# A change to a kernel

A Trainium2 kernel in Tile. Each change is traced through the code before it is run; then its result is given, and at the end why.

## The inputs

From the reference program:

~~~python
D_MODEL = 1024
BATCH = 1
SEQ = 512
DEPTH = 2
N_EVEN = (DEPTH + 1) // 2
N_ODD = DEPTH // 2
NORM_EPS = 1e-6
S5_WIDTH = D_MODEL // 2
S5_GROUP = 16
S5_GROUPS = S5_WIDTH // S5_GROUP
S5_STATE = 64
S5_DT_MIN = 1e-3
S5_DT_MAX = 1e-1
HG_WIDTH = D_MODEL // 2
HG_HEADS = 4
HG_KDIM = HG_WIDTH // HG_HEADS
HG_VDIM = HG_WIDTH // HG_HEADS
HG_CHUNK = 64
IN0_COLS = S5_WIDTH + 2 * HG_HEADS * HG_KDIM + 2 * HG_WIDTH
ATT_HEAD_DIM = 64
ATT_HEADS_PER_GROUP = 8
ATT_BRANCHES = ((128, 1), (512, 4), (2048, 16))
N_BRANCH = len(ATT_BRANCHES)
ATT_BLOCK = 128
ATT_GROUP_WIDTH = ATT_HEADS_PER_GROUP * ATT_HEAD_DIM
IN1_COLS = 3 * N_BRANCH * ATT_GROUP_WIDTH
ROT_DIM = ATT_HEAD_DIM // 4
ROPE_THETA = 500000.0
D_FF = 2816
CONV_W = 3
kernel_name = "hybrid_s5_hgrn2_dilated_convffn"
~~~

The reference program's inputs, by name, type and shape:

~~~text
x: float32 [1, 512, 1024]
positions: int32 [1, 512]
norm_mix: float32 [2, 1024]
norm_ffn: float32 [2, 1024]
norm_final: float32 [1024]
mix_w_in: float32 [1, 1024, 2560]
mix_w_out: float32 [1, 1024, 1024]
s5_A_re: float32 [1, 32, 64]
s5_A_im: float32 [1, 32, 64]
s5_log_dt: float32 [1, 32]
s5_B_re: float32 [1, 32, 64, 16]
s5_B_im: float32 [1, 32, 64, 16]
s5_C_re: float32 [1, 32, 16, 64]
s5_C_im: float32 [1, 32, 16, 64]
s5_D: float32 [1, 32, 16]
s5_glu_w: float32 [1, 512, 512]
s5_glu_b: float32 [1, 512]
hgrn_gamma: float32 [2, 512]
hgrn_norm: float32 [1, 512]
att_w_qkv: float32 [1, 1024, 4608]
att_w_o: float32 [1, 512, 1024]
ffn_w_in: float32 [2, 1024, 5632]
ffn_conv_w: float32 [2, 3, 5632]
ffn_conv_b: float32 [2, 5632]
ffn_w_out: float32 [2, 2816, 1024]
~~~

## The kernel

This version passes the check below. Parts that the changes do not touch are left out, as marked.

~~~python
import math
from contextlib import ExitStack
import numpy as np
import concourse.bass as bass
import concourse.tile as tile
from concourse import mybir
F32 = mybir.dt.float32
F32R = mybir.dt.float32r
I32 = mybir.dt.int32
AF = mybir.ActivationFunctionType
OP = mybir.AluOpType
D = 1024
T = 512
KD = 8
FF = 2816
NF = FF // 128
EPS = 1e-6
PI = math.pi
INV2PI = 1.0 / (2.0 * PI)
MAGIC = 12582912.0
C1 = 6.28125
C2 = 2.0 * PI - C1
TURN_HI = float(np.float32(INV2PI))
TURN_LO = INV2PI - TURN_HI
TWOPI = 6.283185
NEG = -1e30
BF = mybir.dt.bfloat16
LN2A = 0.693359375
LN2B = math.log(2.0) - LN2A
def _const():
# ... lines 31 to 40 left out
    for l in range(5):
        B = 1 << l
# ... lines 43 to 57 left out
MASK, COFF, CONST = _const()
NC1 = COFF["ident"][1]
class Weights:
    def __init__(self, k, ap, unit, first=0):
        self.k, self.ap, self.unit = k, ap, unit
        self.n = ap.shape[1] // unit
        self.per = max(1, 2048 // unit)
        self.at = 0
        self.stage, self.left, self.i = None, 0, 0
        self.first = first
    def load(self):
        k, u = self.k, self.unit
        n = 1 if self.at < self.first else min(self.per, self.n - self.at)
        self.stage, self.left, self.i = k.wst.tile([128, 2048], F32, name="stg"), n, 0
        k.nc.sync.dma_start(self.stage[:, :n * u], self.ap[:, self.at * u:(self.at + n) * u])
    def next(self):
        k, nc, u = self.k, self.k.nc, self.unit
        if self.left == 0:
            self.load()
        s = self.stage[:, self.i * u:(self.i + 1) * u]
        self.i, self.left = self.i + 1, self.left - 1
        hi = k.wsp.tile([128, 1024], F32R, name="whi")
        lo = k.wsp.tile([128, 1024], F32R, name="wlo")
        nc.scalar.activation(hi[:, :u], s, AF.Copy)
        nc.vector.tensor_tensor(lo[:, :u], s, hi[:, :u].bitcast(F32), op=OP.subtract)
        self.at += 1
        return hi, lo
class Chains:
    def __init__(self):
        self.live = []
    def add(self, chain):
        self.live.append(chain)
    def step(self):
        for c in list(self.live):
            if next(c, self) is self:
                self.live.remove(c)
    def drain(self):
        while self.live:
            self.step()
class Kernel:
    def __init__(self, tc, a, out, dbg=None, stop=None):
        self.tc, self.nc, self.a, self.out = tc, tc.nc, a, out
        self.dbg = dbg or (lambda *x: None)
        self.stop = stop
    def run(self):
        tc, nc = self.tc, self.nc
        with ExitStack() as ctx:
            P = lambda name, bufs=1, **kw: ctx.enter_context(tc.tile_pool(name=name, bufs=bufs, **kw))
# ... lines 106 to 111 left out
            self.cst = self.cp.tile([128, CONST.shape[1]], F32, name="cst")
            for name, (u, v) in COFF.items():
                setattr(self, name, self.cst[:, u:v])
            self.gn = self.cp.tile([128, 5, KD], F32, name="gn")
            nc.sync.dma_start(self.gn, self.a["gn"])
            self.s5a = self.cp.tile([128, 3, 32], F32, name="s5a")
            nc.scalar.dma_start(self.s5a, self.a["s5a"])
            nc.scalar.dma_start(self.cst[:, :NC1], self.a["cst"][:, :NC1])
            self.ones = self.cp.tile([128, 128], F32, name="ones")
# ... lines 121 to 128 left out
            self.final()
    def mm3(self, pt, sh, sl, mh, ml, first, last):
        mm = self.nc.tensor.matmul
        mm(pt, sh, mh, start=first, stop=False)
        mm(pt, sl, mh, start=False, stop=False)
        mm(pt, sh, ml, start=False, stop=last)
    def split(self, hi, lo, x, hi_out=None, lo_out=None):
        nc = self.nc
        nc.scalar.activation(hi, x, AF.Copy)
        nc.vector.tensor_tensor(lo, x, hi.bitcast(F32), op=OP.subtract)
    def accbank(self):
        return self.acc.tile([128, T], F32, name="pt")
    def auxbank(self):
        return self.aux.tile([128, T], F32, name="px")
    def rsqrt(self, y, x, pool, n):
        V = self.nc.vector
        t = pool.tile([128, n], F32, name="rqt")
        i = pool.tile([128, n], I32, name="rqi")
        V.tensor_scalar(i, x.bitcast(I32), -0.5, 1597463007.0, op0=OP.mult, op1=OP.add)
        g = i.bitcast(F32)
        for s in range(3):
            V.scalar_tensor_tensor(t, g, -0.5, g, op0=OP.mult, op1=OP.mult)
            V.tensor_tensor(t, t, x, op=OP.mult)
            V.scalar_tensor_tensor(y, t, 1.5, g, op0=OP.add, op1=OP.mult)
            g = y
    def norm(self, gi, split=True):
        self.ngi, self.nsplit = gi, split
        if split:
            self.xh = self.xp.tile([128, KD, T], F32R, name="xh")
            self.xl = self.xp.tile([128, KD, T], F32R, name="xl")
        else:
            self.hg = self.xp.tile([128, KD, T], F32, name="xh")
        self.ss = [self.xp.tile([128, T], F32, name=f"ss{i}") for i in range(2)]
    def norm_add(self, i, x, first=False):
# ... lines 163 to 168 left out
        sq = ss if i < 2 else self.xp.tile([128, T], F32, name=f"sq{i % 2}")
# ... lines 170 to 177 left out
    def rms_cols(self, classes=False):
        nc, ss = self.nc, self.ss
        n = 8 if classes else 4
        pn = self.auxbank()
        for b in range(n):
            for i in range(2):
                x = ss[i][:, 128 * b:128 * b + 128] if b < 4 else ss[i].rearrange("p (i r) -> p r i", r=4)[:, b - 4]
                nc.tensor.matmul(pn[:, b:b + 1], x, self.meanw, start=(i == 0), stop=(i == 1))
        rc = self.xp.tile([128, 8], F32, name="rc")
        ms = self.xp.tile([128, 8], F32, name="ms")
        nc.vector.tensor_scalar(ms[:, :n], pn[:, :n], EPS, None, op0=OP.add)
        self.rsqrt(rc[:, :n], ms[:, :n], self.xp, n)
        return rc
    def rms_rows(self, rc, copy=True):
        nc = self.nc
        pb = self.auxbank()
        for b in range(4):
            nc.tensor.transpose(pb[:, 128 * b:128 * b + 128], rc[:, b:b + 1].to_broadcast([128, 128]), self.ident)
        if not copy:
            return pb
        rs = self.xp.tile([128, T], F32, name="rs")
        nc.scalar.activation(rs, pb, AF.Copy)
        return rs
    def proj(self, w):
        xh, xl = self.xh, self.xl
        hi, lo = w.next()
        pt = self.accbank()
        for q in range(KD):
            b = slice(128 * q, 128 * q + 128)
            self.mm3(pt, hi[:, b], lo[:, b], xh[:, q], xl[:, q], q == 0, q == KD - 1)
        return pt
    def turns(self, r, x, tmp):
        V = self.nc.vector
        V.tensor_scalar(tmp, x, INV2PI, MAGIC, op0=OP.mult, op1=OP.add)
        V.tensor_scalar(tmp, tmp, -MAGIC, None, op0=OP.add)
        V.scalar_tensor_tensor(r, tmp, -C1, x, op0=OP.mult, op1=OP.add)
        V.scalar_tensor_tensor(r, tmp, -C2, r, op0=OP.mult, op1=OP.add)
        V.tensor_scalar(tmp, r, TURN_HI, None, op0=OP.mult)
        V.scalar_tensor_tensor(r, r, TURN_LO, tmp, op0=OP.mult, op1=OP.add)
        V.tensor_scalar(r, r, 0.5, -0.5, op0=OP.min, op1=OP.max)
    def frac(self, eng, x, tmp):
        eng.tensor_scalar(tmp, x, MAGIC, -MAGIC, op0=OP.add, op1=OP.add)
        eng.tensor_tensor(x, x, tmp, op=OP.subtract)
    def sincos(self, s, c, r, scale=TWOPI):
        A = self.nc.scalar
        A.activation(s, r, AF.Sin, scale=scale)
        A.activation(c, r, AF.Sin, scale=0.5 * TWOPI)
        A.activation(c, c, AF.Square)
        A.activation(c, c, AF.Copy, scale=-2.0, bias=1.0)
    def exp(self, out, x, pool, n):
        V = self.nc.vector
        t = lambda name, d=F32: pool.tile([128, n], d, name=name)
# ... lines 230 to 238 left out
        V.tensor_scalar(k, k, 127.0, 0.0, op0=OP.add, op1=OP.max)
        V.tensor_scalar(e, k, 8388608.0, None, op0=OP.mult)
        V.scalar_tensor_tensor(out, p, 1.0, e.bitcast(F32), op0=OP.add, op1=OP.mult)
    def layer0(self):
        tc, nc, a = self.tc, self.nc, self.a
        with ExitStack() as ctx:
            P = lambda name, bufs=1, **kw: ctx.enter_context(tc.tile_pool(name=name, bufs=bufs, **kw))
# ... lines 246 to 248 left out
            x = self.big.tile([128, KD, T], F32, name="H")
# ... lines 250 to 270 left out
            self.u = self.w1.tile([128, 4, T], F32, name="u")
            self.gate = [self.w1.tile([128, T], F32, name=f"gg{h}") for h in range(4)]
            self.v = self.w1.tile([128, 4, T], F32, name="v")
            ch = Chains()
            def gate(h):
                gg = self.gate[h]
                nc.vector.tensor_tensor(gg, self.proj(w), rs, op=OP.mult)
                nc.scalar.activation(gg, gg, AF.Silu)
            with tc.tile_pool(name="s50", bufs=2) as self.s5p, tc.tile_pool(name="s51", bufs=1) as self.s51:
# ... lines 280 to 297 left out
            with tc.tile_pool(name="mo", bufs=1) as mo:
                self.mh = mo.tile([128, KD, T], F32R, name="mh")
                self.ml = mo.tile([128, KD, T], F32R, name="ml")
                with tc.tile_pool(name="hg0", bufs=2) as self.hgp, tc.tile_pool(name="hg1", bufs=1) as self.hg1:
# ... lines 302 to 310 left out
                    self.h = h = self.big.tile([128, KD, T], F32, name="H")
# ... lines 312 to 318 left out
    def tmp(self):
        return self.wk.tile([128, T], F32, name="b", bufs=self.nb)
    def hgrn_small(self):
        nc, w1 = self.nc, self.hg1
        V = nc.vector
        t = lambda name, *s: w1.tile([128, *s], F32, name=name)
# ... lines 325 to 341 left out
        nc, xh, xl, rc = self.nc, self.xh, self.xl, self.rc
        pv = [self.accbank() for _ in range(4)]
# ... lines 344 to 355 left out
    def hgrn_head(self, h, pf, pq, rs):
        nc, wk = self.nc, self.hgp
        V, PL, mm = nc.vector, nc.gpsimd, nc.tensor.matmul
        t = lambda name, *s: wk.tile([128, *s], F32, name=name)
        f, k, q, Q, F = (t(n, T) for n in ("hf", "hk", "hq", "hQ", "hF"))
        V.tensor_tensor(f, pf, rs, op=OP.mult)
# ... lines 362 to 364 left out
        V.tensor_tensor(q, pq, rs, op=OP.mult)
        nc.scalar.activation(q, q, AF.Silu)
        V.tensor_tensor(Q, q, f, op=OP.mult)
# ... lines 368 to 381 left out
        for l in range(9):
            B = 1 << l
# ... lines 384 to 443 left out
        pt = self.auxbank()
# ... lines 445 to 447 left out
        gg = self.gate[h]
        V.scalar_tensor_tensor(gg, pt, self.hng[:, h:h + 1], gg, op0=OP.mult, op1=OP.mult)
        self.split(self.mh[:, 4 + h], self.ml[:, 4 + h], gg)
    def hgrn_inner(self, h, s1, m):
        nc = self.nc
        V = nc.vector
        V.tensor_tensor(m, s1, self.hmask[:, None, :].to_broadcast([128, 4, 112]), op=OP.mult)
        for l in range(5):
            B = 1 << l
            d = m[:, :, 80:112].rearrange("p c (n two b) -> p c n two b", two=2, b=B)[:, :, :, 1]
            V.tensor_tensor(d, d, m[:, :, 16 * l:16 * l + 16].rearrange("p c (n b) -> p c n b", b=B), op=OP.add)
        for s in range(4):
            r = slice(32 * s, 32 * s + 32)
            nc.gpsimd.tensor_copy(self.attd[h % 2][r, :, r], m[r, :, 80:112])
    def glu(self):
        nc = self.nc
        z = self.big.tile([128, KD, T], F32R, name="H")
        for i in range(4):
            self.split(z[:, i], z[:, 4 + i], self.u[:, i])
        gb = self.w1.tile([128, 4], F32, name="glub")
        nc.scalar.dma_start(gb, self.a["glub"])
        w = Weights(self, self.a["w_glu"], 512)
        for m in range(4):
            hi, lo = w.next()
            pt = self.accbank()
            for q in range(4):
                b = slice(128 * q, 128 * q + 128)
                self.mm3(pt, hi[:, b], lo[:, b], z[:, q], z[:, 4 + q], q == 0, q == 3)
            sg = self.tmp()
            nc.scalar.activation(sg, pt, AF.Sigmoid, bias=gb[:, m:m + 1])
            nc.vector.tensor_tensor(sg, sg, self.u[:, m], op=OP.mult)
            im = sg.rearrange("p (i m) -> p m i", i=8)
            nat = lambda x: x[:, m].rearrange("p (m i) -> p m i", i=8)
            self.split(nat(self.mh), nat(self.ml), im)
            yield
    def mix_out(self, w, k0, first):
        nc = self.nc
        for m in range(KD):
            hi, lo = w.next()
            pt = self.accbank()
            for q in range(4):
                b = slice(128 * q, 128 * q + 128)
                self.mm3(pt, hi[:, b], lo[:, b], self.mh[:, k0 + q], self.ml[:, k0 + q], q == 0, q == 3)
            if first:
                xr = self.tmp()
                nc.scalar.dma_start(xr, self.a["xT"][:, m])
                nc.vector.tensor_tensor(self.h[:, m], xr, pt, op=OP.add)
            else:
                nc.vector.tensor_tensor(self.h[:, m], self.h[:, m], pt, op=OP.add)
            yield m
    def s5_small(self):
        nc, a, w1 = self.nc, self.a, self.s51
        G = 32
        sp = self.s5a
        z = lambda name, *s: [w1.tile([128, *s], F32, name=f"{name}{i}") for i in range(2)]
        self.bb = w1.tile([128, 8, 48], F32, name="bb")
        self.ca, self.tz = z("ca", 8, 10, 16), z("tz", 8, 128)
        nc.gpsimd.memset(self.bb, 0.0)
        for i in range(2):
            nc.gpsimd.memset(self.ca[i][:, :, 0], 0.0)
            nc.gpsimd.memset(self.tz[i], 0.0)
        self.s5D = w1.tile([128, 4], F32, name="s5D")
        nc.scalar.dma_start(self.s5D, a["s5D"])
        are, aim, ldt = sp[:, 0], sp[:, 1], sp[:, 2]
        t = lambda name, *s: w1.tile([128, *s], F32, name=name)
        dt, la, ph, tmp = t("dt", G), t("la", G), t("ph", G), t("tmp", G)
        V = nc.vector
        self.exp(dt, ldt, w1, G)
        V.tensor_tensor(la, are, dt, op=OP.mult)
        V.tensor_tensor(ph, aim, dt, op=OP.mult)
        self.turns(ph, ph, tmp)
        jv = self.jv[:, None, :].to_broadcast([128, G, 9])
        ang, tm9, mag, sn, cs = (t(n, G, 9) for n in ("ang", "tm9", "mag", "sn", "cs"))
        V.tensor_tensor(ang, ph[:, :, None].to_broadcast([128, G, 9]), jv, op=OP.mult)
        self.frac(V, ang, tm9)
        V.memset(mag[:, :, 0:1], 1.0)
# ... lines 524 to 528 left out
        V.tensor_tensor(cs, cs, mag, op=OP.mult)
        V.tensor_tensor(sn, sn, mag, op=OP.mult)
# ... lines 531 to 533 left out
        V.tensor_tensor(den, are, are, op=OP.mult)
        V.tensor_tensor(t1, aim, aim, op=OP.mult)
        V.tensor_tensor(den, den, t1, op=OP.add)
# ... lines 537 to 539 left out
        V.tensor_tensor(cre, nr, are, op=OP.mult)
        V.tensor_tensor(t1, ni, aim, op=OP.mult)
        V.tensor_tensor(cre, cre, t1, op=OP.add)
        V.tensor_tensor(cre, cre, den, op=OP.mult)
        V.tensor_tensor(cim, ni, are, op=OP.mult)
        V.tensor_tensor(t1, nr, aim, op=OP.mult)
        V.tensor_tensor(cim, cim, t1, op=OP.subtract)
        V.tensor_tensor(cim, cim, den, op=OP.mult)
        self.cre = cre
        self.cims = t("cims", G)
        V.tensor_scalar(self.cims, cim, self.sgn, None, op0=OP.mult)
# ... lines 551 to 554 left out
        V.tensor_scalar(self.pims, sn, self.sgn, None, op0=OP.mult)
    def s5_in(self, ft, pt, rs):
        nc = self.nc
        ui = self.u[:, ft].rearrange("p (j m) -> p m j", j=8)
        nc.vector.tensor_tensor(ui, pt.rearrange("p (m j) -> p m j", j=8),
                                rs.rearrange("p (m j) -> p m j", j=8), op=OP.mult)
        d = self.dr.tile([8, 128, 64], F32, name="ud")
        nc.scalar.dma_start(d.rearrange("j p m -> p j m"), self.u[:, ft].rearrange("p (j m) -> p j m", j=8))
        U = self.s51.tile([128, 8, 64], F32, name=f"U{ft}")
        nc.scalar.dma_start(U, d.rearrange("j (c g) m -> (j c) g m", g=8))
        self.U.append(U)
    def s5_setup(self, ft):
        nc, a, wk, w1 = self.nc, self.a, self.s5p, self.s51
        gs = slice(8 * ft, 8 * ft + 8)
        V, PL = nc.vector, nc.gpsimd
        t = lambda name, *s, p=wk: p.tile([128, *s], F32, name=name)
        B = lambda ap, s: ap.to_broadcast([128, *s])
        raw = t("raw", 4, 8, 16, p=w1)
        nc.scalar.dma_start(raw, a["s5b"][:, ft])
        b1, b2, c1, c2 = (raw[:, i] for i in range(4))
        bb = self.bb
        bs, tb = t("bs", 8, 16, p=w1), t("tb", 8, 16, p=w1)
        bbm = bb[:, :, 16:32]
        cre = B(self.cre[:, gs, None], (8, 16))
        cim = B(self.cims[:, gs, None], (8, 16))
        V.tensor_tensor(bbm, b1, cre, op=OP.mult)
        V.tensor_tensor(tb, b2, cim, op=OP.mult)
        V.tensor_tensor(bbm, bbm, tb, op=OP.add)
        V.tensor_tensor(bs, b2, cre, op=OP.mult)
        V.tensor_tensor(tb, b1, cim, op=OP.mult)
        V.tensor_tensor(bs, bs, tb, op=OP.subtract)
        g1, g2 = t("g1", 8, 8, 16, p=w1), t("g2", 8, 8, 16, p=w1)
        dims = (8, 8, 16)
        PL.tensor_tensor(g1, B(bbm[:, :, None, :], dims), B(self.pre[:, gs, 7::-1][:, :, :, None], dims), op=OP.mult)
        PL.tensor_tensor(g2, B(bs[:, :, None, :], dims), B(self.pims[:, gs, 7::-1][:, :, :, None], dims), op=OP.mult)
        V.tensor_tensor(g1, g1, g2, op=OP.add)
        gt = t("gt", 8, 192)
        for h in range(2):
            px = self.auxbank()
            for q in range(4):
                nc.tensor.transpose(px[:, 128 * q:128 * q + 128], g1[:, 4 * h + q].rearrange("p j c -> p (j c)"), self.ident)
            pv = px.rearrange("p (q n) -> p q n", q=4)
            nc.scalar.activation(gt[:, 4 * h:4 * h + 4, 0:128], pv, AF.Copy)
            nc.scalar.activation(gt[:, 4 * h:4 * h + 4, 128:192], pv[:, :, 0:64], AF.Copy)
        ca, c_t = self.ca[ft % 2], w1.tile([128, 8, 9, 16], F32, name="g2")
        dims = (8, 9, 16)
        cam = ca[:, :, 1:10]
        PL.tensor_tensor(cam, B(c1[:, :, None, :], dims), B(self.pres[:, gs][:, :, :, None], dims), op=OP.mult)
        PL.tensor_tensor(c_t, B(c2[:, :, None, :], dims), B(self.pim[:, gs][:, :, :, None], dims), op=OP.mult)
        V.tensor_tensor(cam, cam, c_t, op=OP.subtract)
        tz = self.tz[ft % 2]
        for h in range(2):
            px = self.auxbank()
            pv = px.rearrange("p (q n) -> p q n", q=4)
            for q in range(4):
                for r in range(4):
                    g, n = 4 * h + q, 128 - 32 * r
                    for e in range(2):
                        nc.tensor.matmul(pv[32 * r:32 * r + 32, q, 0:n], bb[:, g, 16 - 16 * e:48 - 16 * e],
                                         ca[:, g, 1 - e:9 - e - 2 * r].rearrange("p d c -> p (d c)"),
                                         start=(e == 0), stop=(e == 1))
            for r in range(4):
                o = slice(32 * r, 32 * r + 32)
                nc.scalar.activation(tz[o, 4 * h:4 * h + 4, 32 * r:128], pv[o, :, 0:128 - 32 * r], AF.Copy)
        ang, tmp = (self.tmp().rearrange("p (g m) -> p g m", g=8) for _ in range(2))
        cs, sn, dec = (t(n, 8, 64) for n in ("cs64", "sn64", "dec"))
        PL.tensor_tensor(ang, B(self.psi[:, gs, None], (8, 64)), B(self.mv[:, None, :], (8, 64)), op=OP.mult)
        self.frac(PL, ang, tmp)
        self.sincos(sn, cs, ang, self.sgnt)
        PL.tensor_copy(dec, B(self.mag8[:, gs, None], (8, 64)))
        PL.memset(dec[:, :, 0:1], 0.0)
        return gt, ca, tz, cs, sn, dec
    def s5_chain(self, i, tables):
        if i:
            yield
        yield from self.s5_data(i, tables)
        yield
        tables = self.s5_setup(i + 2)
        yield
        yield from self.s5_data(i + 2, tables)
    def s5_data(self, ft, tables):
        nc = self.nc
        V, PL = nc.vector, nc.gpsimd
        gt, ca, tz, cs, sn, dec = tables
        U = self.U[ft]
        pa, pb = self.auxbank(), self.auxbank()
        for g in range(8):
            o = slice(64 * g, 64 * g + 64)
            nc.tensor.matmul(pa[:, o], gt[:, g, 0:128], U[:, g], start=True, stop=True)
            nc.tensor.matmul(pb[:, o], gt[:, g, 64:192], U[:, g], start=True, stop=True)
        f = lambda ap: ap.rearrange("p g m -> p (g m)")
        z, t2, zs = self.tmp(), self.tmp(), self.tmp()
        V.tensor_tensor(z, pa, f(cs), op=OP.mult)
        V.tensor_tensor(t2, pb, f(sn), op=OP.mult)
        V.tensor_tensor(z, z, t2, op=OP.add)
        V.tensor_tensor_scan(zs, f(dec), z, 0.0, op0=OP.mult, op1=OP.add)
        yield
        pz = self.auxbank()
        nc.tensor.matmul(pz, self.swap, zs, start=True, stop=True)
        X = self.tmp().rearrange("p (g m) -> p g m", g=8)
        PL.memset(X[:, :, 0:1], 0.0)
        z3 = lambda ap: ap.rearrange("p (g m) -> p g m", g=8)[:, :, 0:63]
        V.tensor_tensor(t2, pz, f(sn), op=OP.mult)
        PL.tensor_tensor(z, zs, f(cs), op=OP.mult)
        V.tensor_tensor(X[:, :, 1:64], z3(z), z3(t2), op=OP.subtract)
        yield
        py = self.auxbank()
        for g in range(8):
            o = py[:, 64 * g:64 * g + 64]
            nc.tensor.matmul(o, tz[:, g], U[:, g], start=True, stop=False)
            nc.tensor.matmul(o, ca[:, g, 2:10].rearrange("p d c -> p (d c)"), X[:, g], start=False, stop=True)
        ys = self.tmp()
        nc.scalar.activation(ys, py, AF.Copy)
        d = self.dr.tile([8, 128, 64], F32, name="yd")
        nc.scalar.dma_start(d.rearrange("i (c g) m -> (i c) (g m)", g=8), ys)
        yb = self.tmp()
        nc.scalar.dma_start(yb.rearrange("p (i m) -> p i m", i=8), d.rearrange("i p m -> p i m"))
        yield
        V.scalar_tensor_tensor(yb, self.u[:, ft], self.s5D[:, ft:ft + 1], yb, op0=OP.mult, op1=OP.add)
        nc.scalar.activation(self.u[:, ft], yb, AF.Gelu_apprx_tanh)
    def ffn(self, layer, gi):
        tc, nc, a, h = self.tc, self.nc, self.a, self.h
        V = nc.vector
        with tc.tile_pool(name="wkf", bufs=2) as self.wk, tc.tile_pool(name="ff1", bufs=1) as p1:
            self.nb = 5
            cw = p1.tile([128, 2 * NF, 4], F32, name="cw")
            nc.scalar.dma_start(cw, a["conv"][:, layer])
            ah = p1.tile([128, NF, T], F32R, name="ah")
            al = p1.tile([128, NF, T], F32R, name="al")
            hus = [p1.tile([128, T + 2], F32, name=f"hu{i}") for i in range(4)]
            for x in hus:
                nc.gpsimd.memset(x[:, 0:2], 0.0)
            w = Weights(self, a[f"w_f{layer}"], 1024)
            ahead = [self.proj(w) for _ in range(3)]
            rs = self.rms_rows(self.rms_cols())
            for j in range(NF):
                half = []
                for s in range(2):
                    f = 2 * j + s
                    x, pt, y = hus[f % 4], ahead.pop(0), self.tmp()
                    if f + 3 < 2 * NF:
                        ahead.append(self.proj(w))
                    V.tensor_tensor(x[:, 2:], pt, rs, op=OP.mult)
                    nc.scalar.activation(y, x[:, 2:], AF.Identity, scale=cw[:, f, 2:3], bias=cw[:, f, 3:4])
                    V.scalar_tensor_tensor(y, x[:, 1:T + 1], cw[:, f, 1:2], y, op0=OP.mult, op1=OP.add)
                    V.scalar_tensor_tensor(y, x[:, 0:T], cw[:, f, 0:1], y, op0=OP.mult, op1=OP.add)
                    half.append(y)
                nc.scalar.activation(half[0], half[0], AF.Silu)
                V.tensor_tensor(half[0], half[0], half[1], op=OP.mult)
                self.split(ah[:, j], al[:, j], half[0])
            w = Weights(self, a[f"w_g{layer}"], 1024)
            self.norm(gi, layer == 0)
            i = 8
            for m in range(KD):
                pt = self.accbank()
                for q in range(NF):
                    if i == 8:
                        (hi, lo), i = w.next(), 0
                    b = slice(128 * i, 128 * i + 128)
                    self.mm3(pt, hi[:, b], lo[:, b], ah[:, q], al[:, q], q == 0, q == NF - 1)
                    i += 1
                V.tensor_tensor(h[:, m], h[:, m], pt, op=OP.add)
                self.norm_add(m, h[:, m])
    def attention(self):
        tc, nc, a, h = self.tc, self.nc, self.a, self.h
        with ExitStack() as ctx:
            P = lambda name, bufs=1, **kw: ctx.enter_context(tc.tile_pool(name=name, bufs=bufs, **kw))
            self.p1, self.wk, self.dr = P("at1"), P("at2", 2), P("drat", 2, space=bass.MemoryType.DRAM)
            p1, self.nb = self.p1, 1
            self.rq = None
            self.rope_tables()
            self.abf = p1.tile([128, 4, 128], BF, name="abf")
            nc.vector.tensor_copy(self.abf[:, 0], self.ident)
            mask = p1.tile([128, 3, 128], F32, name="mask")
            nc.scalar.dma_start(mask, a["mask"])
            nc.vector.tensor_copy(self.abf[:, 1:4], mask)
            self.kp = [[p1.tile([128, T], F32, name=f"kp{i}{e}") for e in range(2)] for i in range(2)]
            for i in range(2):
                for e in range(2):
                    nc.gpsimd.memset(self.kp[i][e], 0.0)
            self.oh = p1.tile([128, 4, T], F32R, name="oh")
            self.ol = p1.tile([128, 4, T], F32R, name="ol")
            w = Weights(self, a["w_qkv"], 768)
            ch = Chains()
            for hp in range(4):
                pair = dict(mx=self.wk.tile([128, 3, 2, 4], F32, name="mx"), nm=self.wk.tile([128, 3, 2, 4], F32, name="nm"),
                            dn=self.wk.tile([128, 3, 2, 4], F32, name="dn"), v=[], p={})
                for g in range(3):
                    for qk in self.att_proj(g, w, pair):
                        ch.step()
                    ch.add(self.att_scores(hp, g, pair, qk))
                    if g == 2:
                        ch.add(self.att_merge(hp, pair))
            for _ in self.att_out(Weights(self, a["w_oa"], 384), 0, 3):
                ch.step()
            ch.drain()
            self.norm(3)
            for m in self.att_out(Weights(self, a["w_ob"], 1024), 3, 1):
                self.norm_add(m, h[:, m])
    def att_out(self, w, k0, n):
        nc, h = self.nc, self.h
        i, per = 0, w.unit // (128 * n)
        for m in range(KD):
            if m % per == 0:
                hi, lo = w.next()
            pt = self.accbank()
            for q in range(n):
                c = 128 * ((m % per) * n + q)
                b = slice(c, c + 128)
                self.mm3(pt, hi[:, b], lo[:, b], self.oh[:, k0 + q], self.ol[:, k0 + q], q == 0, q == n - 1)
            nc.vector.tensor_tensor(h[:, m], h[:, m], pt, op=OP.add)
            yield m
    def rope_tables(self):
        nc, p1 = self.nc, self.p1
        pi = p1.tile([128, 8], I32, name="posi")
        pf = p1.tile([128, 8], F32, name="posf")
        nc.scalar.dma_start(pi, self.a["pos"])
        nc.vector.tensor_copy(pf, pi)
        ang, tmp, sn, cs = (p1.tile([128, 8, 8], F32, name=n) for n in ("rang", "rtmp", "rsn", "rcs"))
        nc.vector.tensor_tensor(ang, pf[:, :, None].to_broadcast([128, 8, 8]),
                                self.freq[:, None, :].to_broadcast([128, 8, 8]), op=OP.mult)
        self.turns(ang, ang, tmp)
        self.sincos(sn, cs, ang)
        self.rsn, self.rcs = sn, cs
    def att_proj(self, g, w, pair):
        nc, wk, xh, xl = self.nc, self.wk, self.xh, self.xl
        V, PL, A = nc.vector, nc.gpsimd, nc.scalar
        t = lambda name, *s, **kw: wk.tile([128, *s], F32, name=name, **kw)
        c = 0 if g == 0 else 4
        blk = lambda x, q, b: x[:, q, 128 * b:128 * b + 128] if g == 0 else x[:, q].rearrange("p (i r) -> p r i", r=4)[:, b]
        pj = [self.accbank() for _ in range(4)]
        for u in range(4):
            hi, lo = w.next()
            for b in range(4):
                for j in range(2):
                    q, s = 2 * u + j, slice(384 * j, 384 * j + 384)
                    self.mm3(pj[b][:, 0:384], blk(xh, q, b), blk(xl, q, b), hi[:, s], lo[:, s], q == 0, q == KD - 1)
            if u < 3:
                yield
        if self.rq is None:
            self.rc = self.rms_cols(classes=True)
            self.rq = self.p1.tile([128, 8], F32, name="rq")
            nc.vector.tensor_scalar(self.rq, self.rc, 0.125, None, op0=OP.mult)
        rc, rq = self.rc, self.rq
        qk, v = t("qk", 4, 256), t(f"v{g}", 4, 128)
        for b in range(4):
            A.activation(qk[:, b, 0:128], pj[b][:, 0:128], AF.Copy, scale=rq[:, c + b:c + b + 1])
            V.tensor_scalar(qk[:, b, 128:256], pj[b][:, 128:256], rc[:, c + b:c + b + 1], None, op0=OP.mult)
            A.activation(v[:, b], pj[b][:, 256:384], AF.Copy, scale=rc[:, c + b:c + b + 1])
        pair["v"].append(v)
        hd = qk.rearrange("p b (n d) -> p b n d", d=64)
        x1, x2 = hd[:, :, :, 0:8], hd[:, :, :, 8:16]
        tb = lambda x: x[:, c:c + 4, None, :].to_broadcast([128, 4, 4, 8])
        r1, r2, r3, r4 = (t(n, 4, 4, 8, bufs=1) for n in ("r1", "r2", "r3", "r4"))
        PL.tensor_tensor(r1, x1, tb(self.rcs), op=OP.mult)
        PL.tensor_tensor(r2, x2, tb(self.rsn), op=OP.mult)
        PL.tensor_tensor(r3, x2, tb(self.rcs), op=OP.mult)
        PL.tensor_tensor(r4, x1, tb(self.rsn), op=OP.mult)
        PL.tensor_tensor(x1, r1, r2, op=OP.subtract)
        PL.tensor_tensor(x2, r3, r4, op=OP.add)
        yield qk
    def att_scores(self, hp, g, pair, qk):
        nc, wk = self.nc, self.wk
        V, PL, A, mm = nc.vector, nc.gpsimd, nc.scalar, nc.tensor.matmul
        t = lambda name, *s, **kw: wk.tile([128, *s], F32, name=name, **kw)
        ax = mybir.AxisListType.X
        mx, nm, dn, ps = pair["mx"], pair["nm"], pair["dn"], pair["p"]
        qT = t("qT", T)
        kp = self.kp[(3 * hp + g) % 2]
        for n in range(2):
            px = self.auxbank()
            for b in range(4):
                nc.tensor.transpose(px[:, 128 * b:128 * b + 128], qk[:, b, 128 * n:128 * n + 128], self.ident)
            if n == 0:
                V.tensor_copy(qT, px)
            else:
                A.activation(kp[0][0:64], px[0:64], AF.Copy)
                V.tensor_copy(kp[1][64:128], px[64:128])
        yield
        for e in range(2):
            m, n_, d = mx[:, g, e], nm[:, g, e], dn[:, g, e]
            if g == 0:
                p = t("p0", 4, 256, bufs=4)
                for i in range(2):
                    sc = self.auxbank().rearrange("p (b n) -> p b n", b=2)
                    for j in range(2):
                        b = 2 * i + j
                        lo_ = 128 if b == 0 else 0
                        mm(sc[:, j, lo_:], self.abf[:, 0], self.abf[:, 1 + lo_ // 128:3].rearrange("p a b -> p (a b)"), start=True, stop=False)
                        mm(sc[:, j, lo_:], qT[:, 128 * b:128 * b + 128], kp[e][:, 128 * b - 128 + lo_:128 * b + 128], start=False, stop=True)
                    if i == 0:
                        V.tensor_reduce(m[:, 0:1], sc[:, 0, 128:], axis=ax, op=OP.max)
                        V.tensor_reduce(m[:, 1:2], sc[:, 1], axis=ax, op=OP.max)
                    else:
                        V.tensor_reduce(m[:, 2:4], sc, axis=ax, op=OP.max)
                    V.tensor_scalar(n_[:, 2 * i:2 * i + 2], m[:, 2 * i:2 * i + 2], -1.0, None, op0=OP.mult)
                    for j in range(2):
                        b = 2 * i + j
                        lo_ = 128 if b == 0 else 0
                        A.activation(p[:, b, lo_:], sc[:, j, lo_:], AF.Exp, bias=n_[:, b:b + 1], accum_out=d[:, b:b + 1])
            else:
                p = t(f"p{g}", 4, 128, bufs=4)
                sb = self.auxbank()
                sc = sb.rearrange("p (b n) -> p b n", b=4)
                mm(sb, self.abf[:, 0], self.abf[:, 1 + g, None, :].to_broadcast([128, 4, 128]), start=True, stop=False)
                for b in range(4):
                    mm(sc[:, b], qT[:, 128 * b:128 * b + 128], kp[e][:, 128 * b:128 * b + 128], start=False, stop=(b == 3))
                V.tensor_reduce(m, sc, axis=ax, op=OP.max)
                V.tensor_scalar(n_, m, -1.0, None, op0=OP.mult)
                for b in range(4):
                    A.activation(p[:, b], sc[:, b], AF.Exp, bias=n_[:, b:b + 1], accum_out=d[:, b:b + 1])
            ps[g, e] = p
            yield
    def att_merge(self, hp, pair):
        nc, wk = self.nc, self.wk
        V, PL, A, mm = nc.vector, nc.gpsimd, nc.scalar, nc.tensor.matmul
        t = lambda name, *s, **kw: wk.tile([128, *s], F32, name=name, **kw)
        mx, dn, ps, vs = pair["mx"], pair["dn"], pair["p"], pair["v"]
        for _ in range(3):
            yield
        xc, xn, yc, yn = (t(n, 4, 4) for n in ("xc", "xn", "yc", "yn"))
        st = lambda x, i: x[:, :, 2 * i:2 * i + 2].rearrange("p b e -> p e b")
        e12, m12, tm = t("e12", 2, 2, 4), st(xc, 0), t("tm", 2, 4)
        V.tensor_tensor(m12, mx[:, 1], mx[:, 2], op=OP.max)
# ... lines 879 to 884 left out
        V.tensor_tensor(s12, s12, tm, op=OP.add)
        V.tensor_copy(st(xn, 0), mx[:, 0])
        V.tensor_copy(st(xn, 1), dn[:, 0])
        dc, dnn = self.dr.tile([T, 4], F32, name="dc"), self.dr.tile([T, 4], F32, name="dnn")
# ... lines 889 to 891 left out
        nc.sync.dma_start(yn, dc.rearrange("(b p) n -> p b n", p=128))
        yield
        wt = t("wt", 3, 2, 4)
        for own, other, i in ((xn, yn, 0), (xc, yc, 1)):
            M, ee = t("gM", 2, 4), t("gee", 2, 2, 4)
            V.tensor_tensor(M, st(own, 0), st(other, 0), op=OP.max)
            V.tensor_tensor(ee[:, 0], st(own, 0), M, op=OP.subtract)
            V.tensor_tensor(ee[:, 1], st(other, 0), M, op=OP.subtract)
            fe = ee.rearrange("p a e b -> p (a e b)")
            A.activation(fe, fe, AF.Exp)
            V.tensor_tensor(tm, ee[:, 0], st(own, 1), op=OP.mult)
            V.tensor_tensor(M, ee[:, 1], st(other, 1), op=OP.mult)
            V.tensor_tensor(M, M, tm, op=OP.add)
            V.reciprocal(M, M)
            V.tensor_tensor(wt[:, i], ee[:, 0], M, op=OP.mult)
        V.tensor_tensor(wt[:, 2], wt[:, 1], e12[:, 1], op=OP.mult)
        V.tensor_tensor(wt[:, 1], wt[:, 1], e12[:, 0], op=OP.mult)
        yield
        pT = {}
        flip = 0
        for e in range(2):
            for g in range(3):
                p, wv = ps[g, e], wt[:, g, e]
                if g == 0:
                    PL.tensor_tensor(p[:, 0, 128:], p[:, 0, 128:], wv[:, 0:1].to_broadcast([128, 128]), op=OP.mult)
                    PL.tensor_tensor(p[:, 1:4], p[:, 1:4], wv[:, 1:4, None].to_broadcast([128, 3, 256]), op=OP.mult)
                    blocks = [(b, j) for b in range(4) for j in range(2) if b or j]
                    src = lambda x: p[:, x[0], 128 * x[1]:128 * x[1] + 128]
                else:
                    PL.tensor_tensor(p, p, wv[:, :, None].to_broadcast([128, 4, 128]), op=OP.mult)
                    blocks = [(b, 0) for b in range(4)]
                    src = lambda x: p[:, x[0]]
                for i in range(0, len(blocks), 4):
                    part = blocks[i:i + 4]
                    px, o = self.auxbank(), t("pT", T, bufs=8)
                    for n, x in enumerate(part):
                        nc.tensor.transpose(px[:, 128 * n:128 * n + 128], src(x), self.ident)
                        pT[g, e, x] = o[:, 128 * n:128 * n + 128]
                    n = 128 * len(part)
                    if flip:
                        V.tensor_copy(o[:, :n], px[:, :n])
                    else:
                        A.activation(o[:, :n], px[:, :n], AF.Copy)
                    flip ^= 1
                yield
        on, oc = self.auxbank(), self.auxbank()
        for b in range(4):
            for e in range(2):
                s, hc = slice(64 * e, 64 * e + 64), slice(128 * b, 128 * b + 128)
                todo = [(on, 0, b - 1 + j, (b, j)) for j in range(2) if b or j]
                for i, (o, g, kb, x) in enumerate(todo):
                    mm(o[s, hc], vs[g][:, kb, s], pT[g, e, x], start=(i == 0), stop=(i == len(todo) - 1))
                for g in (1, 2):
                    mm(oc[s, hc], vs[g][:, b, s], pT[g, e, (b, 0)], start=(g == 1), stop=(g == 2))
        o = self.tmp()
        A.activation(o, on, AF.Copy)
        ov = o.rearrange("p (i r) -> p r i", r=4)
        V.tensor_tensor(ov, oc.rearrange("p (r i) -> p r i", r=4), ov, op=OP.add)
        self.split(self.oh[:, hp], self.ol[:, hp], o)
    def final(self):
        tc, nc, h = self.tc, self.nc, self.h
        with tc.tile_pool(name="wkl", bufs=8) as wk:
            rs = self.rms_rows(self.rms_cols(), copy=False)
            for i in range(KD):
                o = wk.tile([128, T], F32, name="o")
                nc.vector.tensor_tensor(o, self.hg[:, i], rs, op=OP.mult)
                (nc.scalar if i % 2 else nc.sync).dma_start(self.out[:, i], o)
def _blocks(W, ms, ks=None):
    W = np.asarray(W)
    out = []
    for m in ms:
        for k in (ks if ks is not None else range(W.shape[0] // 128)):
            out.append(W[128 * k:128 * k + 128, 128 * m:128 * m + 128])
    return np.concatenate(out, 1)
def _pack(inp):
    f = lambda n: np.asarray(inp[n])
    o = {"cst": CONST, "mask": MASK.reshape(128, 3, 128)}
    o["xT"] = f("x")[0].T.reshape(KD, 128, T).transpose(1, 0, 2)
    g = np.stack([f("norm_mix")[0], f("norm_ffn")[0], f("norm_mix")[1], f("norm_ffn")[1], f("norm_final")])
    o["gn"] = g.reshape(5, KD, 128).transpose(2, 0, 1)
    W = f("mix_w_in")[0]
    perm = np.arange(512).reshape(4, 8, 16).transpose(0, 2, 1).reshape(-1)
    u = W[:, :512][:, perm]
    bl = lambda c: _blocks(W[:, c:c + 128], [0])
    fq = [np.concatenate([bl(1024 + 128 * h), bl(512 + 128 * h)], 1) for h in range(4)]
    v = W[:, 1536:2048].reshape(KD, 128, 512).transpose(1, 0, 2).reshape(128, -1)
    o["w_mix"] = np.concatenate([*[_blocks(u, range(4), (2 * k, 2 * k + 1)) for k in range(4)], _blocks(W[:, 2048:], range(4)), v, *fq], 1)
    o["w_glu"] = _blocks(f("s5_glu_w")[0][perm][:, perm], range(4))
    o["glub"] = f("s5_glu_b")[0][perm].reshape(4, 128).T
    Wo = f("mix_w_out")[0]
    o["w_moa"] = _blocks(Wo[:512][perm], range(KD))
    o["w_mob"] = _blocks(Wo[512:], range(KD))
    o["gamma"] = f("hgrn_gamma").reshape(2, 4, 128).transpose(2, 0, 1)
    o["hng"] = f("hgrn_norm")[0].reshape(4, 128).T
    dup = lambda x: np.concatenate([x, x], 0)
    A = f("s5_A_re")[0], f("s5_A_im")[0], np.repeat(f("s5_log_dt")[0][:, None], 64, 1)
    o["s5a"] = np.stack([dup(x.T) for x in A], 1)
    cat = lambda x, y: np.concatenate([x, y], 0)
    br, bi = (f(n)[0].transpose(1, 0, 2) for n in ("s5_B_re", "s5_B_im"))
    cr, ci = (f(n)[0].transpose(2, 0, 1) for n in ("s5_C_re", "s5_C_im"))
    s5b = np.stack([cat(br, bi), cat(bi, br), cat(cr, ci), cat(ci, cr)], 1)
    o["s5b"] = s5b.reshape(128, 4, 4, 8, 16).transpose(0, 2, 1, 3, 4)
    o["s5D"] = f("s5_D")[0].reshape(512)[perm].reshape(4, 128).T
    order = [x for j in range(NF) for x in (j, NF + j)]
    cw = np.concatenate([f("ffn_conv_w"), f("ffn_conv_b")[:, None]], 1).reshape(2, 4, 2 * NF, 128)
    o["conv"] = cw.transpose(3, 0, 2, 1)[:, :, order]
    for l in range(2):
        o[f"w_f{l}"] = _blocks(f("ffn_w_in")[l], order)
        o[f"w_g{l}"] = _blocks(f("ffn_w_out")[l], range(KD))
    Wq = f("att_w_qkv")[0].reshape(KD, 128, 3, 3, 4, 128)
    o["w_qkv"] = Wq.transpose(1, 4, 3, 0, 2, 5).reshape(128, -1)
    Wo = f("att_w_o")[0]
    o["w_oa"] = _blocks(Wo, range(KD), range(3))
    o["w_ob"] = _blocks(Wo, range(KD), [3])
    pos = f("positions")[0]
    o["pos"] = np.concatenate([pos.reshape(4, 128).T, pos.reshape(128, 4)], 1)
    return {k: np.ascontiguousarray(v) for k, v in o.items()}
def kernel(**inputs):
    import concourse.bacc as bacc
    from concourse.bass_utils import run_bass_kernel_spmd
    nc = bacc.Bacc("TRN2", target_bir_lowering=False, num_devices=1)
    arrays = _pack(inputs)
    a = {n: nc.dram_tensor(n, x.shape, mybir.dt.from_np(x.dtype), kind="ExternalInput").ap() for n, x in arrays.items()}
    out = nc.dram_tensor("out", (128, KD, T), F32, kind="ExternalOutput").ap()
    with tile.TileContext(nc) as tc:
        Kernel(tc, a, out).run()
    r = run_bass_kernel_spmd(nc, [arrays], core_ids=[0])
    return np.ascontiguousarray(r.results[0]["out"].transpose(2, 1, 0).reshape(1, T, D))
~~~

## The check

Each version is built for the chip and then run in the instruction-level simulator with its race detector on. The run must end, and the outputs must be finite and agree with the reference within bounds. A version can fail by a data race, a semaphore race, a deadlock, NaN or inf, wrong values, a read of memory that it has not written, or a refusal by the build. The simulator fills memory that was never written with NaN and refuses most reads of bytes that still belong to an earlier tile. Tile gives a tile its slot at its first write; tiles of one tag take their slots in the order in which the code first writes them, while other ready work may be reordered; a deadlock over slots is found when the kernel is built. The race detector takes semaphore waits and drains, with what follows from them, as order. Queue order serves between TensorE's matmuls and transposes, except in the row-tile case below; on another engine it does not order a compute instruction's write after an earlier compute instruction's read, whatever the distance. It also counts as data races, when nothing orders them, two engines on one PSUM bank and 32-partition quadrant, reads included; two matmuls from different row tiles of one tiling mode into one bank and quadrant; and two Pool instructions in which different Q7 cores both read or both write the same 16 partitions, the cores being counted from each operand's start partition. A wait on an engine's compute instruction covers its earlier compute instructions. Most reads of SBUF or PSUM bytes last written under another tensor's name are refused, padding included.

## Change 1, to the kernel above

~~~diff
--- before.py
+++ after.py
@@ -603,19 +603,16 @@
         PL.tensor_tensor(c_t, B(c2[:, :, None, :], dims), B(self.pim[:, gs][:, :, :, None], dims), op=OP.mult)
         V.tensor_tensor(cam, cam, c_t, op=OP.subtract)
         tz = self.tz[ft % 2]
-        for h in range(2):
-            px = self.auxbank()
-            pv = px.rearrange("p (q n) -> p q n", q=4)
-            for q in range(4):
-                for r in range(4):
-                    g, n = 4 * h + q, 128 - 32 * r
-                    for e in range(2):
-                        nc.tensor.matmul(pv[32 * r:32 * r + 32, q, 0:n], bb[:, g, 16 - 16 * e:48 - 16 * e],
-                                         ca[:, g, 1 - e:9 - e - 2 * r].rearrange("p d c -> p (d c)"),
-                                         start=(e == 0), stop=(e == 1))
+        pv = self.auxbank()[:, 0:256].rearrange("p (q n) -> p q n", q=2)
+        for g in range(8):
+            for e in range(2):
+                nc.tensor.matmul(pv[32 * (g % 4):32 * (g % 4) + 32, g // 4], bb[:, g, 16 - 16 * e:48 - 16 * e],
+                                 ca[:, g, 1 - e:9 - e].rearrange("p d c -> p (d c)"), start=(e == 0), stop=(e == 1))
+        tv = tz.rearrange("p (q g) n -> p g q n", g=4)
+        for g in range(4):
             for r in range(4):
-                o = slice(32 * r, 32 * r + 32)
-                nc.scalar.activation(tz[o, 4 * h:4 * h + 4, 32 * r:128], pv[o, :, 0:128 - 32 * r], AF.Copy)
+                nc.scalar.activation(tv[32 * r:32 * r + 32, g, :, 32 * r:128],
+                                     pv[32 * g:32 * g + 32, :, 0:128 - 32 * r], AF.Copy)
         ang, tmp = (self.tmp().rearrange("p (g m) -> p g m", g=8) for _ in range(2))
         cs, sn, dec = (t(n, 8, 64) for n in ("cs64", "sn64", "dec"))
         PL.tensor_tensor(ang, B(self.psi[:, gs, None], (8, 64)), B(self.mv[:, None, :], (8, 64)), op=OP.mult)
@@ -739,12 +736,18 @@
             for hp in range(4):
                 pair = dict(mx=self.wk.tile([128, 3, 2, 4], F32, name="mx"), nm=self.wk.tile([128, 3, 2, 4], F32, name="nm"),
                             dn=self.wk.tile([128, 3, 2, 4], F32, name="dn"), v=[], p={})
+                last = hp == 3
+                if last:
+                    w = Weights(self, a["w_qkl"], 1024)
                 for g in range(3):
-                    for qk in self.att_proj(g, w, pair):
+                    for qk in self.att_proj(g, w, pair, not last):
                         ch.step()
                     ch.add(self.att_scores(hp, g, pair, qk))
                     if g == 2:
                         ch.add(self.att_merge(hp, pair))
+                if last:
+                    for _ in self.att_values(w, pair):
+                        ch.step()
             for _ in self.att_out(Weights(self, a["w_oa"], 384), 0, 3):
                 ch.step()
             ch.drain()
@@ -776,32 +779,58 @@
         self.turns(ang, ang, tmp)
         self.sincos(sn, cs, ang)
         self.rsn, self.rcs = sn, cs
-    def att_proj(self, g, w, pair):
-        nc, wk, xh, xl = self.nc, self.wk, self.xh, self.xl
+    def token_block(self, g, x, q, b):
+        return x[:, q, 128 * b:128 * b + 128] if g == 0 else x[:, q].rearrange("p (i r) -> p r i", r=4)[:, b]
+    def att_product(self, g, w, n):
+        pj = [self.accbank() for _ in range(4)]
+        per = w.unit // n
+        for u in range(KD // per):
+            hi, lo = w.next()
+            for b in range(4):
+                for j in range(per):
+                    q, s = per * u + j, slice(n * j, n * j + n)
+                    self.mm3(pj[b][:, 0:n], self.token_block(g, self.xh, q, b), self.token_block(g, self.xl, q, b),
+                             hi[:, s], lo[:, s], q == 0, q == KD - 1)
+            if u < KD // per - 1:
+                yield
+        return pj
+    def att_values(self, w, pair):
+        nc, A, V = self.nc, self.nc.scalar, self.nc.vector
+        v = [self.wk.tile([128, 4, 128], F32, name=f"v{g}") for g in range(3)]
+        pair["v"] += v
+        pj = yield from self.att_product(1, w, 256)
+        for b in range(4):
+            A.activation(v[1][:, b], pj[b][:, 0:128], AF.Copy, scale=self.rc[:, 4 + b:5 + b])
+            V.tensor_scalar(v[2][:, b], pj[b][:, 128:256], self.rc[:, 4 + b:5 + b], None, op0=OP.mult)
+        yield
+        pt, vt = self.proj(w), self.tmp()
+        V.tensor_copy(vt, pt)
+        yield
+        px = self.auxbank()
+        for b in range(4):
+            nc.tensor.transpose(px[:, 128 * b:128 * b + 128], vt[:, 128 * b:128 * b + 128], self.ident)
+        for b in range(4):
+            A.activation(v[0][:, b], px[:, 128 * b:128 * b + 128], AF.Copy, scale=self.rc[:, b:b + 1])
+    def att_proj(self, g, w, pair, values):
+        nc, wk = self.nc, self.wk
         V, PL, A = nc.vector, nc.gpsimd, nc.scalar
         t = lambda name, *s, **kw: wk.tile([128, *s], F32, name=name, **kw)
         c = 0 if g == 0 else 4
-        blk = lambda x, q, b: x[:, q, 128 * b:128 * b + 128] if g == 0 else x[:, q].rearrange("p (i r) -> p r i", r=4)[:, b]
-        pj = [self.accbank() for _ in range(4)]
-        for u in range(4):
-            hi, lo = w.next()
-            for b in range(4):
-                for j in range(2):
-                    q, s = 2 * u + j, slice(384 * j, 384 * j + 384)
-                    self.mm3(pj[b][:, 0:384], blk(xh, q, b), blk(xl, q, b), hi[:, s], lo[:, s], q == 0, q == KD - 1)
-            if u < 3:
-                yield
+        pj = yield from self.att_product(g, w, 384 if values else 256)
         if self.rq is None:
             self.rc = self.rms_cols(classes=True)
             self.rq = self.p1.tile([128, 8], F32, name="rq")
             nc.vector.tensor_scalar(self.rq, self.rc, 0.125, None, op0=OP.mult)
         rc, rq = self.rc, self.rq
-        qk, v = t("qk", 4, 256), t(f"v{g}", 4, 128)
+        qk = t("qk", 4, 256)
         for b in range(4):
             A.activation(qk[:, b, 0:128], pj[b][:, 0:128], AF.Copy, scale=rq[:, c + b:c + b + 1])
             V.tensor_scalar(qk[:, b, 128:256], pj[b][:, 128:256], rc[:, c + b:c + b + 1], None, op0=OP.mult)
-            A.activation(v[:, b], pj[b][:, 256:384], AF.Copy, scale=rc[:, c + b:c + b + 1])
-        pair["v"].append(v)
+        if values:
+            v = t(f"v{g}", 4, 128)
+            for b in range(4):
+                A.activation(v[:, b], pj[b][:, 256:384], AF.Copy, scale=rc[:, c + b:c + b + 1])
+            pair["v"].append(v)
         hd = qk.rearrange("p b (n d) -> p b n d", d=64)
         x1, x2 = hd[:, :, :, 0:8], hd[:, :, :, 8:16]
         tb = lambda x: x[:, c:c + 4, None, :].to_broadcast([128, 4, 4, 8])
@@ -913,8 +942,8 @@
             for g in range(3):
                 p, wv = ps[g, e], wt[:, g, e]
                 if g == 0:
-                    PL.tensor_tensor(p[:, 0, 128:], p[:, 0, 128:], wv[:, 0:1].to_broadcast([128, 128]), op=OP.mult)
-                    PL.tensor_tensor(p[:, 1:4], p[:, 1:4], wv[:, 1:4, None].to_broadcast([128, 3, 256]), op=OP.mult)
+                    V.tensor_tensor(p[:, 0, 128:], p[:, 0, 128:], wv[:, 0:1].to_broadcast([128, 128]), op=OP.mult)
+                    V.tensor_tensor(p[:, 1:4], p[:, 1:4], wv[:, 1:4, None].to_broadcast([128, 3, 256]), op=OP.mult)
                     blocks = [(b, j) for b in range(4) for j in range(2) if b or j]
                     src = lambda x: p[:, x[0], 128 * x[1]:128 * x[1] + 128]
                 else:
@@ -999,7 +1028,12 @@
         o[f"w_f{l}"] = _blocks(f("ffn_w_in")[l], order)
         o[f"w_g{l}"] = _blocks(f("ffn_w_out")[l], range(KD))
     Wq = f("att_w_qkv")[0].reshape(KD, 128, 3, 3, 4, 128)
-    o["w_qkv"] = Wq.transpose(1, 4, 3, 0, 2, 5).reshape(128, -1)
+    Wq = Wq.transpose(1, 4, 3, 0, 2, 5)
+    o["w_qkv"] = Wq[:, :3].reshape(128, -1)
+    last = Wq[:, 3]
+    o["w_qkl"] = np.concatenate([last[:, :, :, :2].reshape(128, -1),
+                                 last[:, 1:, :, 2].transpose(0, 2, 1, 3).reshape(128, -1),
+                                 last[:, 0, :, 2].reshape(128, -1)], 1)
     Wo = f("att_w_o")[0]
     o["w_oa"] = _blocks(Wo, range(KD), range(3))
     o["w_ob"] = _blocks(Wo, range(KD), [3])
~~~

### Trace

1. Hunks in order.
 - s5_setup: one aux bank (columns 0:256) instead of two. 16 matmuls write 32-partition strips, and 16 ScalarE copies go from strip g to rows 32r of `tz`.
 - attention: pair `hp == 3` uses new weights `w_qkl` (unit 1024), calls `att_proj` with values False, then runs `att_values`.
 - att_proj: split into `token_block`, `att_product` and `att_values`. Touches acc banks `pt`, tags `v0..v2`, tag `b`, one aux bank.
 - att_merge: two multiplies on `p0` move from `PL` to `V`.
 - _pack: `w_qkv` keeps three pairs; `w_qkl` is added.

2. Are the s5 values the same? The matmul is `pv[32*(g%4):..., g//4]` with `bb[:, g, 16-16*e:48-16*e]` (32 columns) and `ca[:, g, 1-e:9-e]` (8*16 = 128 columns). The old code computed that same product four times, cut to 128-32r columns. g=0 goes to partitions 0-31, columns 0:128; g=5 to 32-63, columns 128:256; g=7 to 96-127, columns 128:256. `tz.rearrange("p (q g) n -> p g q n", g=4)` gives group 4q+g, which matches g//4 and g%4. The copy for r=3 has shape [32, 2, 32] on both sides. The values and the written region of `tz` match the old ones; the area left of 32r stays at the memset zero.

3. Do accumulation bits clash? Groups 0 and 4 share bank and quadrant. The Trainium skill's PSUM page says that a `first_mm` clears bits over the bank and the quadrants written. Group 0 issues e=0 and e=1 before group 4's e=0, and matmuls complete in program order, so no open group is cleared. All matmuls contract over 128 partitions, so these are column tiles, not different row tiles. The copies read a tile whose 16 matmuls were traced earlier, and Tile supplies that wait. Start partitions are 0/32/64/96 on both sides.

4. Weight packing. After the transpose `Wq` is (p, hp, branch, q, qkv, 128). `w_qkv` now has 3*9216 = 27648 columns, which is 36 units of 768; three pairs consume 3*3*4 = 36. `w_qkl` has 3*8*256 = 6144, then 8*256 = 2048, then 1024: 9216 columns, 9 units of 1024. Consumption is 3*2 + 2 + 1 = 9. Loads take 2,2,2,2,1 units and fit the 2048-wide stage. With n=256, `per` is 4; u=0 takes q 0..3 and u=1 takes q 4..7. Indices agree.

5. Value arithmetic. Branches 1 and 2 both used the class order and columns 4+b of `rc`; `att_product(1, w, 256)` does the same. Branch 0 comes from `self.proj(w)` as [value column, token], is copied to `vt`, transposed per block, and scaled by `rc[:, b:b + 1]`. That equals the former product. `pair["v"] += v` extends the list in place, so a merge that already holds `vs = pair["v"]` sees the entries.

6. Is v written before merge 3 reads it? `att_values` yields once in the product, once after v1/v2, once after `vt`: 3 steps. Merge 3 spends these on `for _ in range(3): yield`. v0 is written on leaving, before the next step, and merge 3 reads `vs` at its last segment. Its `mx[:, 2]` is read at its 4th step; scores for g=2, added just before it, write it at their 2nd and 3rd steps. This closes.

7. How many steps does an older chain get now? Count merge's segments: 3 yields, one after `nc.sync.dma_start(yn, ...)`, one after `V.tensor_tensor(wt[:, 1], ...)`, then one per (e, g), 6. That makes 11 yields, so the final segment with `self.split(self.oh[:, hp], self.ol[:, hp], o)` runs on the 12th step. Left-out lines of att_merge could only add yields.

8. Before the change, pair hp+1 gave 3 branches * (3 yields + `yield qk`) = 12 steps, exactly enough: merge 2 ended inside pair 3. Afterwards `att_proj` for pair 3 yields once in `att_product` (`if u < KD // per - 1` with KD // per = 2) and once at `yield qk`: 2 per branch.
 - g=0: merge 2 at steps 1, 2.
 - g=1: steps 3, 4.
 - g=2: steps 5, 6.
 - `att_values`: steps 7, 8, 9.
 Step 9 is the fourth (e, g) segment, (1, 0). Three steps are missing.

9. What reads `oh[:, 2]` next? `for _ in self.att_out(Weights(self, a["w_oa"], 384), 0, 3): ch.step()`. The generator body for m=0 runs up to `yield m` before the first `ch.step()`. It issues `self.mm3(pt, ..., self.oh[:, k0 + q], self.ol[:, k0 + q], ...)` for q = 0, 1, 2. For q=2 it reads `oh[:, 2]` and `ol[:, 2]`. Merge 0 wrote index 0 in pair 1 and merge 1 index 1 in pair 2; index 2 has no writer yet. m=1 and m=2 run after merge 2's steps 10 and 11 and read it too. Step 12, after m=2, writes it; only m=3 onward reads real data.

10. Could Tile put the write first? Tile derives dependencies from traced order; the read is traced before the write, so the write waits for the read instead. No other code writes `oh[:, 2]`: the tiles `oh` and `ol` have only the split in merge as writer, with no memset. The bytes are therefore unwritten, or hold an older tensor's data, on every schedule.

11. Would the build stop earlier over slots? `pT` has 8 slots and merge 2 uses 4 per e, 8 in all, held to its step 12. Merge 3 runs 6 steps behind, so its first `pT` falls in that same step but after merge 2 in `live`; the slots are free in code order. `wt`, `xc` and `mx` have 2 slots for two live pairs. `b` has one slot: `vt` is read by the transposes before merge 2's `o` is first written. `qT` for g=1 starts in the step in which g=0 does its last scores, after them. No cycle.

12. The `V` multiplies in att_merge have both SBUF inputs starting at partition 0 and are legal; Tile orders them against the transposes. Left-out parts of run are not guessed at.

13. Weighing: the s5 rewrite, the packing and the values hold. The shorter pair 3 leaves merge 2 unfinished when the output projection starts, and this is certain on every schedule. The forecast is that the simulator meets matmuls reading `oh[:, 2]` and `ol[:, 2]` before any write. Should those bytes turn out never written at all, the same read would be a read of memory that the version has not written.

Verdict before the run: it reads memory that it has not written, or goes out of bounds (chance of passing: 3 in 100).

### Result

The version read memory that it had not written, or went out of bounds.

~~~text
RuntimeError: Attempt to read data for sbuf tensor oh_5259 (id: 584) accessed memory that's potentially conflicting with
  - ah_2853 (line 679, 
~~~

## Trying a fix

Steps 8 and 9 found it: `oh_5259` is the tile whose index 2 the m=0 matmuls read; `ah_2853` (line 679) is the earlier tensor on those bytes; the message is cut there. Merge 2 must retire before `att_out`; stepping until one chain remains keeps merge 3 overlapping it.

~~~diff
--- before.py
+++ after.py
@@ -749,4 +749,6 @@
                     for _ in self.att_values(w, pair):
                         ch.step()
+                    while len(ch.live) > 1:
+                        ch.step()
             for _ in self.att_out(Weights(self, a["w_oa"], 384), 0, 3):
                 ch.step()
~~~

The loop should run three times: the g=2 scores retire at the first step and merge 2 at the third, its twelfth, so `oh[:, 2]` and `ol[:, 2]` are written before any read. Merge 3 stays six steps behind, with all `v` entries traced. Its first `pT` tiles still follow merge 2's last reads. The remaining risk is a race, a slot cycle or wrong values in merge 3, hidden by the first fault; the counts speak against them. Chance of passing: 88 in 100.

The patched version passed the check.

The loop makes merge 2 end before `att_out`, and the run met no refused read, race, slot cycle or wrong value; the patched version was not run on a chip. It does not show the count of three, but the loop's condition holds without that count. The patch cures the fault. It gives up projection matmuls between those steps; yields inside `att_product` would be another place to mend.

## Why change 1 failed

Tile takes dependencies from the traced order, so a write traced after a read cannot supply it. The check refuses most reads of another tile's bytes, and it refused this one. Before the change, the yields of pair 3's projections alone gave merge 2 its 12 steps.

A chip would be harmed (not run): the code makes m = 0, 1 and 2 multiply leftover bytes in place of head pair 2's output.

The trace in hindsight. The forecast before the first run was right. Steps 7 to 9 decided it, and recounting gives the same numbers, including (1, 0) as the ninth segment and three reads before the write. Step 10 left open whether the bytes were never written or held older data; the message settles it as `ah`'s bytes. Step 7 rested partly on the left-out lines of att_merge, which could only have added yields. The failing run stopped at this read, but the patched version passes with the strips, packing and values of steps 2 to 5.

To carry over. When a change alters how often a generator yields, and those yields drive other chains, recount the steps each pending chain receives before the first reader of its result. Here the kernel before the change gave merge 2 exactly the 12 it needs before `att_out`.
